# A change to a kernel

A Trainium2 kernel in raw Bass. Each change is traced through the code before it is run; then its result is given, and at the end why.

## The inputs

From the reference program:

~~~python
D_MODEL = 1024
BATCH = 1
SEQ = 512
DEPTH = 2
DEC_BATCH = 8
DEC_SEQ = 1
PAST_LEN = 256
PAGE_SIZE = 128
H_A = 4
DK_A = 128
DV_A = 128
RET_CHUNK = 128
ROPE_BASE = 10000.0
H_B = 4
DH_B = 64
DV_B = 2 * DH_B
Q_BLOCK = 128
N_BUCKETS = 32
MAX_DISTANCE = 128
H_C = 8
DH_C = 64
R_DECAY = 64
R_A = 64
R_V = 32
R_G = 160
LNX_EPS = 64e-5
W_AQ = H_A * DK_A
W_A = H_A * DV_A
W_BQK = H_B * 2 * DH_B
W_B = H_B * DV_B
W_C = H_C * DH_C
D_FF = 4 * D_MODEL
RET_COLS = 2 * W_AQ + 2 * W_A
DIFF_COLS = 2 * W_BQK + W_B
RWKV_COLS = 3 * W_C + R_DECAY + R_A + R_G
GATE_COLS = 3 * D_MODEL
IN_COLS = RET_COLS + DIFF_COLS + RWKV_COLS + GATE_COLS
EPS = 1e-6
kernel_name = 'hybrid_retention_diffattn_rwkv7_decoder_step'
~~~

The reference program's inputs, by name, type and shape:

~~~text
x_prompt: float32 [1, 512, 1024]
x_sample: float32 [8, 1, 1024]
c_prompt: float32 [1, 1024]
c_sample: float32 [8, 1024]
cache_k_diff: float32 [2, 20, 128, 4, 128]
cache_v_diff: float32 [2, 20, 128, 4, 128]
page_table: int32 [8, 2]
state_ret: float32 [2, 8, 4, 128, 128]
state_rwkv: float32 [2, 8, 8, 64, 64]
state_shift: float32 [2, 8, 1, 1824]
rel_bias: float32 [32, 4]
w_ada: float32 [2, 1024, 6144]
b_ada: float32 [2, 6144]
norm1: float32 [2, 1024]
norm2: float32 [2, 1024]
w_in: float32 [2, 1024, 8480]
qk_norm_q: float32 [2, 64]
qk_norm_k: float32 [2, 64]
lambda_q1: float32 [2, 64]
lambda_k1: float32 [2, 64]
lambda_q2: float32 [2, 64]
lambda_k2: float32 [2, 64]
subln_diff: float32 [2, 128]
mu_shift: float32 [2, 1824]
w0: float32 [2, 512]
w_decay_up: float32 [2, 64, 512]
a0: float32 [2, 512]
w_a_up: float32 [2, 64, 512]
w_g_up: float32 [2, 160, 512]
v0: float32 [1, 512]
w_v_down: float32 [1, 512, 32]
w_v_up: float32 [1, 32, 512]
k_k: float32 [2, 512]
k_a: float32 [2, 512]
r_k: float32 [2, 8, 64]
lnx_g: float32 [2, 512]
lnx_b: float32 [2, 512]
w_up_a: float32 [2, 512, 1024]
w_up_b: float32 [2, 512, 1024]
w_up_c: float32 [2, 512, 1024]
w_out: float32 [2, 1024, 1024]
w_ff1: float32 [2, 1024, 4096]
w_ff2: float32 [2, 4096, 1024]
~~~

## The kernel

This version passes the check below. Parts that the changes do not touch are left out, as marked.

~~~python
import math
from contextlib import ExitStack
import numpy as np
import concourse.bass as bass
from concourse import mybir
F32 = mybir.dt.float32
F32R = mybir.dt.float32r
I32 = mybir.dt.int32
ALU = mybir.AluOpType
ACT = mybir.ActivationFunctionType
AX = mybir.AxisListType
P = 128
# ... lines 13 to 15 left out
MT = SEQ // P
DEC = 8
T = SEQ + DEC
TH = T // 2
# ... lines 20 to 23 left out
HA, DA = 4, 128
HB, DB, DVB = 4, 64, 128
# ... lines 26 to 63 left out
def shape_constants():
# ... lines 65 to 83 left out
    before = same & (i[:, None] < i[None, :])
# ... lines 85 to 100 left out
    sc = DA ** -0.5
# ... lines 102 to 125 left out
    bb, hh, cc = r // 8, (r // 2) % 4, r % 2
# ... lines 127 to 136 left out
class Count:
    def __init__(self, sem):
        self.sem, self.base, self.i, self.per, self.j = sem, 0, None, 0, 0
    def next(self, by=1):
        self.j += by
        if self.i is None:
            self.base, self.j = self.base + self.j, 0
            return self.base
        return self.i * self.per + (self.base + self.j)
    def skip(self, n):
        assert self.i is None
        self.base += n
    def enter(self, i, per):
        self.i, self.per = i, per
    def leave(self, n):
        assert self.j == self.per, (self.j, self.per)
        self.base, self.i, self.j = self.base + n * self.per, None, 0
# ... lines 154 to 160 left out
def build(nc, a, consts, outs):
# ... lines 162 to 165 left out
    V, S, G, PE = nc.vector, nc.scalar, nc.gpsimd, nc.tensor
    with ExitStack() as ctx:
# ... lines 168 to 195 left out
        arena = sb("arena", AR)[:, :]
# ... lines 197 to 207 left out
        pb = [ctx.enter_context(nc.psum_tensor(f"pb{i}", [P, 512], F32))[:, :] for i in range(8)]
        def at(base, off, *dims):
            n = 1
            for d in dims:
                n *= d
            ap = base[:, off:off + n]
            if len(dims) == 2:
                return ap.rearrange("p (a b) -> p a b", a=dims[0])
            if len(dims) == 3:
                return ap.rearrange("p (a b c) -> p a b c", a=dims[0], b=dims[1])
            if len(dims) == 4:
                return ap.rearrange("p (a b c d) -> p a b c d", a=dims[0], b=dims[1], c=dims[2])
            return ap
        def C(name, *dims):
            return at(cst, COL[name][0], *(dims or (COL[name][1],)))
# ... lines 223 to 226 left out
        ident, ones, blk = C("ident"), C("ones"), C("blk")
        eps = small[:, 0:1]
        eps_ln = small[:, 1:2]
        lam = small[:, 2:3]
        def sem(name):
            return ctx.enter_context(nc.semaphore(name))
        sems = {n: sem(n) for n in (
            "split_high", "split_ready", "split_free", "y_split", "slot0_full", "slot1_full", "slot2_full", "slot3_full", "slot0_free", "slot1_free", "slot2_free", "slot3_free", "loaded", "states_loaded", "stored",
# ... lines 235 to 241 stand in the diff
        split_high, split_ready, split_free = sems["split_high"], sems["split_ready"], sems["split_free"]
        y_split_ready = sems["y_split"]
        loaded, stored = sems["loaded"], sems["stored"]
        states_loaded = sems["states_loaded"]
        dve_for_sp = sems["dve_for_sp"]
        page_full, page_free = [sems["page0_full"], sems["page1_full"]], sems["page_free"]
        scores_ready, scores_read, logits_ready = sems["scores_ready"], sems["scores_read"], sems["logits_ready"]
        exp_ready, weights_ready = sems["exp_ready"], sems["weights_ready"]
        turned, turned_read = sems["turned"], sems["turned_read"]
        values_ready, values_read = sems["values_ready"], sems["values_read"]
        slot_full = [sems[f"slot{n}_full"] for n in range(4)]
        slot_free = [sems[f"slot{n}_free"] for n in range(4)]
        def counts():
            c = {
                "split_high": Count(split_high), "split_ready": Count(split_ready), "split_free": Count(split_free),
                "pe_full": [Count(s) for s in slot_full], "sp_free": [Count(s) for s in slot_free],
                "dve_from_pe": Count(pe_for_dve), "pe_from_dve": Count(dve_for_pe),
                "act_from_pe": Count(pe_for_act), "pe_from_act": Count(act_for_pe),
                "act_from_dve": Count(dve_for_act), "dve_from_act": Count(act_for_dve),
                "dve": Chain(V, sems["dve_done"]), "act": Chain(S, sems["act_done"]),
                "loaded": Count(loaded), "stored": Count(stored),
                "sp_from_dve": Count(dve_for_sp),
            }
            return c
        def clear():
            with nc.Block() as block:
                @block.gpsimd
                def _(g):
                    for s in sems.values():
                        g.sem_clear(s)
        def mm(out, lhsT, rhs, start=True, stop=True):
            return PE.matmul(out, lhsT, rhs, start=start, stop=stop, skip_group_check=True)
        def tr(out, in_):
            return PE.transpose(out, in_, ident[0:in_.shape[0], 0:in_.shape[0]])
        def bc(ap, shape, *dims):
            for d in dims:
                ap = ap.unsqueeze(d)
            return ap.broadcast_to(shape)
        mult, add, sub, amax = ALU.mult, ALU.add, ALU.subtract, ALU.max
# ... lines 281 to 313 left out
        c["loaded"].skip(9 * 16)
        with nc.Block() as block:
# ... lines 316 to 320 left out
            def _(pe):
                for k in range(KD):
                    if k >= 4:
                        pe.wait_ge(dve_for_pe, c["pe_from_dve"].next())
# ... lines 325 to 327 left out
                pe.wait_ge(dve_for_pe, c["pe_from_dve"].next(5))
# ... lines 329 to 331 left out
                pe.wait_ge(dve_for_pe, c["pe_from_dve"].next())
# ... lines 333 to 340 left out
            def _(v):
                dv = c["dve"]
                for k in range(KD):
                    v.wait_ge(pe_for_dve, c["dve_from_pe"].next())
# ... lines 345 to 350 left out
                v.wait_ge(pe_for_dve, c["dve_from_pe"].next())
                dv(V.tensor_copy(csT.rearrange("p k s -> p (k s)"), pb[0][:, 0:72]))
                V.sem_inc(dve_for_pe, 1)
                v.wait_ge(pe_for_dve, c["dve_from_pe"].next())
# ... lines 355 to 358 left out
                V.sem_inc(dve_for_sp, 1)
            @block.sync
            def _(sp):
                sp.wait_ge(dve_for_sp, c["sp_from_dve"].next())
# ... lines 363 to 366 left out
        with nc.Fori(0, DEPTH) as l:
# ... lines 368 to 376 left out
            def load_w(sp, slot, src, k=8):
                sp.wait_ge(slot_free[slot], c["sp_free"][slot].next())
                n = src.shape[1]
                sp.dma_start(at(ring[slot], 0, k, 4096 // k)[:, :, 0:n],
                             src.rearrange("(k p) n -> p k n", p=P)).then_inc(slot_full[slot], 16)
            def load_w4(sp, slot, src):
                sp.wait_ge(slot_free[slot], c["sp_free"][slot].next())
                sp.dma_start(at(ring[slot], 0, 4, 512), src.rearrange("(k p) n -> p k n", p=P)).then_inc(slot_full[slot], 16)
# ... lines 385 to 419 left out
            with nc.Block() as block:
                @block.sync
                def _(sp):
                    n = 0
                    for name in PROW:
                        r0, nr = PROW[name]
                        if name == "v0":
                            src = a["v0"].rearrange("o (r c) -> (o r) c", c=P)
                        elif name == "mu":
                            mu = L("mu_shift")
                            sp.dma_start(arena[r0 + 14:r0 + 15, 0:32], mu[14 * P:RW].rearrange("(o c) -> o c", o=1)).then_inc(loaded, 16)
                            src = mu[0:14 * P].rearrange("(r c) -> r c", c=P)
                            n += 1
                        elif name == "r_k":
                            src = L("r_k").rearrange("(r h) d -> r (h d)", h=2)
                        else:
                            src = L(name).rearrange("(r c) -> r c", c=P)
                        sp.dma_start(arena[r0:r0 + src.shape[0], 0:P], src).then_inc(loaded, 16)
# ... lines 438 to 450 left out
            with nc.Block() as block:
# ... lines 452 to 455 left out
                def _(v):
                    dv = c["dve"]
                    v.wait_ge(pe_for_dve, c["dve_from_pe"].next())
# ... lines 459 to 477 left out
            with nc.Block() as block:
# ... lines 479 to 491 left out
                def _(pe):
                    for i in range(3):
                        for s in range(5):
# ... lines 495 to 500 left out
                            if s:
                                pe.wait_ge(dve_for_pe, c["pe_from_dve"].next())
# ... lines 503 to 506 left out
                def _(v):
                    with v.Fori(0, 3) as i:
                        c["dve_from_pe"].enter(i, 8)
                        c["dve"].enter(i, 8)
                        for s in range(5):
                            if s < 4:
                                v.wait_ge(pe_for_dve, c["dve_from_pe"].next())
# ... lines 514 to 516 left out
                            if s:
                                v.wait_ge(pe_for_dve, c["dve_from_pe"].next())
# ... lines 519 to 524 left out
            def norm_stage(gain, shift0, scale0, spill):
                with nc.Block() as block:
                    ht = at(arena, 4160, KD, T)
                    @block.vector
                    def _(v):
# ... lines 530 to 535 left out
                        dv(V.tensor_scalar(coef, modT[:, scale0:scale0 + KD, :], 1.0, None, add))
                        dv(V.tensor_tensor(coef, coef, bc(PR(gain), [P, KD, 9], 2), mult))
                        v.wait_ge(act_for_dve, c["dve_from_act"].next())
                        dv(V.reciprocal(rstd, rstd))
                        for part in range(2):
                            ks = slice(4 * part, 4 * part + 4)
                            dv(V.tensor_tensor(ht[:, ks], xT[:, ks], bc(rstd, [P, 4, T], 1), mult))
                            for k in range(4 * part, 4 * part + 4):
                                V.tensor_scalar(ht[:, k, 0:SEQ], ht[:, k, 0:SEQ], coef[:, k, 0:1],
                                                modT[:, shift0 + k, 0:1], mult, add)
                            dv(V.tensor_tensor(ht[:, ks, SEQ:T], ht[:, ks, SEQ:T], coef[:, ks, 1:9], mult))
                            dv(V.tensor_tensor(ht[:, ks, SEQ:T], ht[:, ks, SEQ:T],
                                               modT[:, shift0 + 4 * part:shift0 + 4 * part + 4, 1:9], add))
                            V.sem_inc(dve_for_act, 1)
                        for part in range(2):
                            ks = slice(4 * part, 4 * part + 4)
# ... lines 552 to 554 left out
                    def _(pe):
                        sq = at(arena, 0, KD, T)
                        for k in range(KD):
                            if k % 4 == 0:
                                pe.wait_ge(dve_for_pe, c["pe_from_dve"].next())
# ... lines 560 to 564 left out
                    def _(s):
# ... lines 566 to 570 left out
                        for part in range(2):
                            ks = slice(4 * part, 4 * part + 4)
# ... lines 573 to 575 left out
                    if spill:
                        @block.sync
                        def _(sp):
                            sp.dma_start(x_spill, x_raw).then_inc(stored, 16)
                            sp.wait_ge(stored, c["stored"].next(16))
            norm_stage("norm1", 0, 8, True)
            def token_major(col0, n_blocks):
                with nc.Block() as block:
# ... lines 584 to 588 left out
                    def _(pe):
                        for n in range(2 * n_blocks):
# ... lines 591 to 593 left out
                            for m in range(5):
                                if u == 0:
                                    pe.wait_ge(act_for_pe, c["pe_from_act"].next())
                                for k in range(4):
                                    tk = slice((4 * u + k) * T + m * P, (4 * u + k) * T + (m + 1) * P)
                                    for x, (h, w) in enumerate(((0, wh), (1, wh), (0, wl))):
# ... lines 600 to 605 left out
                        c["pe_from_act"].skip(5)
# ... lines 607 to 618 left out
                                c["act"](S.activation(arena[0:r, (b * 5 + m) * 512:(b * 5 + m + 1) * 512],
                                                      pb[m][0:r, :], ACT.Copy))
                                S.sem_inc(act_for_pe, 1)
                            if b + 1 < n_blocks:
                                split_hi(s, w_split, 2 * b + 3, (b + 1) % 2, 1, first=False)
                    @block.vector
                    def _(v):
                        for n in range(2 * n_blocks):
# ... lines 627 to 646 stand in the diff
            rot = [at(arena, 10240, 5, 512), at(arena, 12800, 5, 512)]
            qkT = at(arena, 0, 8, T)
            with nc.Block() as block:
                pe_part, dve_part = heads_to_columns(None, rot, qkT)
# ... lines 651 to 657 stand in the diff
                @block.vector
                def _(v):
                    dv = c["dve"]
                    tmp = at(arena, 15360, 5, HA, 64)
                    for n, (cn, sn) in enumerate((("cosq", "sinq"), ("cosk", "sink"))):
                        x = at(arena, n * 2560, 20, 2, 64).rearrange("p (m h) t d -> p m h t d", m=5)
                        o = at(arena, 10240 + n * 2560, 20, 2, 64).rearrange("p (m h) t d -> p m h t d", m=5)
                        cs = bc(C(cn, 5, 64), [P, 5, HA, 64], 2)
                        sn_ = bc(C(sn, 5, 64), [P, 5, HA, 64], 2)
                        x1, x2, o1, o2 = x[:, :, :, 0, :], x[:, :, :, 1, :], o[:, :, :, 0, :], o[:, :, :, 1, :]
                        dv(V.tensor_tensor(o1, x1, cs, mult))
                        dv(V.tensor_tensor(tmp, x2, sn_, mult))
                        dv(V.tensor_tensor(o1, o1, tmp, sub))
                        dv(V.tensor_tensor(o2, x1, sn_, mult))
                        dv(V.tensor_tensor(tmp, x2, cs, mult))
                        dv(V.tensor_tensor(o2, o2, tmp, add))
                    dve_part(v)
                    kt = at(arena, 12800, MT, HA, P)
                    dv(V.tensor_tensor(kt, kt, bc(C("tail"), [P, MT, HA, P], 1, 3), mult))
# ... lines 677 to 706 stand in the diff
                    V.sem_inc(dve_for_pe, 1)
                    v.wait_ge(pe_for_dve, c["dve_from_pe"].next())
                    dv(V.tensor_copy(oa[0:DEC, MT, :], pb[1][0:DEC, :]))
                @block.tensor
# ... lines 711 to 737 stand in the diff
                                   qkT[:, h, SEQ + b:SEQ + b + 1])
                    t.then_inc(pe_for_dve, 1)
                    pe.wait_ge(dve_for_pe, c["pe_from_dve"].next())
                    for h in range(HA):
                        t = tr(pb[1][0:DEC, h * P:(h + 1) * P], od[:, h, :])
                    t.then_inc(pe_for_dve, 1)
                @block.sync
                def _(sp):
                    sr = L("state_ret").rearrange("b h d e -> d b h e")
                    so = Lo(ret_s).rearrange("b h d e -> d b h e")
                    for b in range(DEC):
# ... lines 749 to 758 stand in the diff
                dv(V.tensor_reduce(ms, sq.rearrange("p m (g d) -> p (m g) d", d=width), AX.X, add))
                V.sem_inc(dve_for_act, 1)
                v.wait_ge(act_for_dve, c["dve_from_act"].next())
                dv(V.reciprocal(ms, ms))
                og = o.rearrange("p m (g d) -> p (m g) d", d=width)
                dv(V.tensor_tensor(og, og, bc(ms, [P, groups, width], 2), mult))
            def act_root(s, ms, width):
                s.wait_ge(dve_for_act, c["act_from_dve"].next())
                c["act"](S.activation(ms, ms, ACT.Sqrt, bias=eps, scale=1.0 / width))
                S.sem_inc(act_for_dve, 1)
            with nc.Block() as block:
                oa = at(x_raw, 0, 5, 512)
                sg = at(arena, 10240, 5, 512)
                sq = at(arena, 12800, 5, 512)
                ms = small[:, 160:180]
                pe_part, dve_part = heads_to_columns(None, [oa], yT)
# ... lines 775 to 780 stand in the diff
                    act_root(s, ms, DA)
                @block.vector
                def _(v):
                    dv = c["dve"]
                    head_rms(v, dv, oa, sq, ms, 20, DA)
                    dv(V.tensor_tensor(sg, sg, Z(3), mult))
                    dv(V.tensor_tensor(oa, oa, sg, mult))
                    dve_part(v)
                @block.tensor
# ... lines 790 to 792 left out
            zq, zk, zv = Z(0), Z(1), Z(2)
            qkT2 = at(arena, 10240, 8, T)
            biasT = at(arena, 14912, HB, SEQ)
            with nc.Block() as block:
                sq = at(arena, 7680, 5, 512)
                ms = [small[:, 160:200], small[:, 200:240]]
                pe_part, dve_part = heads_to_columns(None, [zq, zk], qkT2)
                @block.vector
                def _(v):
                    dv = c["dve"]
                    dv(V.tensor_scalar(BR("qn"), BR("qn"), DB ** -0.5, None, mult))
                    for n, (z, g) in enumerate(((zq, "qn"), (zk, "kn"))):
                        head_rms(v, dv, z, sq, ms[n], 40, DB)
                        zg = z.rearrange("p m (g d) -> p (m g) d", d=DB)
                        dv(V.tensor_tensor(zg, zg, bc(BR(g), [P, 40, DB], 1), mult))
                    V.sem_inc(dve_for_sp, 1)
# ... lines 809 to 817 left out
                def _(sp):
# ... lines 819 to 821 left out
                    sp.wait_ge(dve_for_sp, c["sp_from_dve"].next())
                    for z, op, os in ((zk, k_p, k_s), (zv, v_p, v_s)):
                        sp.dma_start(Lo(op).rearrange("o (m p) h d -> p (o m) (h d)", p=P), z[:, 0:MT, :]).then_inc(stored, 16)
                        sp.dma_start(Lo(os).rearrange("b o h d -> b (o h d)"), z[0:DEC, MT, :]).then_inc(stored, 16)
                    sp.wait_ge(stored, c["stored"].next(64))
            ob = at(arena, 0, 5, 512)
            with nc.Block() as block:
# ... lines 829 to 832 left out
                units = [(h, qb) for h in range(HB) for qb in range(MT)]
                NU = len(units)
# ... lines 835 to 837 left out
                def _(v):
                    dv = c["dve"]
                    for n in range(NU + 1):
                        if n < NU:
                            h, qb = units[n]
                            kw = (qb + 1) * P
# ... lines 844 to 847 left out
                            for cc in range(2):
                                V.tensor_tensor(sn[:, cc, 0:kw], pb[2 * (n % 2) + cc][:, 0:kw], biasT[:, h, SEQ - kw:SEQ],
                                                add).then_inc(scores_read, 1)
                            v.wait_ge(scores_read, 2 * (n + 1))
                            dv(V.tensor_reduce(t8[:, 0:2], sn[:, :, 0:kw], AX.X, amax))
                            V.tensor_scalar(t8[:, 2:4], t8[:, 0:2], -1.0, None, mult).then_inc(logits_ready, 1)
                        if n:
                            h, qb = units[n - 1]
                            kw = (qb + 1) * P
# ... lines 857 to 860 left out
                            dv(V.tensor_scalar(pn[:, 1, 0:kw], pn[:, 1, 0:kw], t8[:, 7:8], None, mult))
                            if n >= 3:
                                v.wait_ge(turned, n - 2)
                            V.scalar_tensor_tensor(aw[(n - 1) % 2][:, 0:kw], pn[:, 0, 0:kw], t8[:, 6:7], pn[:, 1, 0:kw],
# ... lines 865 to 867 left out
                def _(s):
                    for n in range(NU + 2):
                        if n < NU:
                            kw = (units[n][1] + 1) * P
# ... lines 872 to 874 left out
                            for cc in range(2):
                                t = S.activation(p_[:, n % 2, cc, 0:kw], s_[:, n % 2, cc, 0:kw], ACT.Exp,
                                                 bias=st8(n)[:, 2 + cc:3 + cc], accum_out=st8(n)[:, 4 + cc:5 + cc])
                            t.then_inc(exp_ready, 1)
                        if 1 <= n <= NU:
                            qb = units[n - 1][1]
                            s.wait_ge(turned, n)
                            if n >= 3:
                                s.wait_ge(values_ready, n - 2)
                            S.activation(aT[(n - 1) % 2][:, 0:qb + 1, :], at(pb[4 + (n - 1) % 2], 0, MT, P)[:, 0:qb + 1, :],
                                         ACT.Copy).then_inc(turned_read, 1)
                        if n >= 2:
                            h, qb = units[n - 2]
                            s.wait_ge(values_ready, n - 1)
                            S.activation(ob[:, qb, h * P:(h + 1) * P], pb[6 + n % 2][:, 0:P], ACT.Copy)\
# ... lines 890 to 904 stand in the diff
                            pe.wait_ge(weights_ready, n)
                            if n >= 3:
                                pe.wait_ge(turned_read, n - 2)
                            for kb in range(qb + 1):
                                t = tr(pb[4 + (n - 1) % 2][:, kb * P:(kb + 1) * P], aw[(n - 1) % 2][:, kb * P:(kb + 1) * P])
                            t.then_inc(turned, 1)
                        if n >= 2:
                            h, qb = units[n - 2]
                            pe.wait_ge(turned_read, n - 1)
                            if n >= 4:
                                pe.wait_ge(values_read, n - 3)
                            for kb in range(qb + 1):
                                t = mm(pb[6 + n % 2][:, 0:P], aT[n % 2][:, kb, :], zv[:, kb, h * P:(h + 1) * P],
                                       start=(kb == 0), stop=(kb == qb))
                            t.then_inc(values_ready, 1)
            with nc.Block() as block:
# ... lines 921 to 934 left out
                def _(sp):
                    n = 0
                    for src in (a["cache_k_diff"], a["cache_v_diff"]):
                        for b in range(DEC):
                            if n >= 2:
                                sp.wait_ge(page_free, n - 1)
                            for g in range(NPG):
                                pid = sp.value_load(pages[0:1, b * NPG + g:b * NPG + g + 1], min_val=0,
                                                    max_val=a["cache_k_diff"].shape[1] - 1)
                                sp.dma_start(pg[b % 2][:, g, :], src[bass.ds(l, 1), bass.ds(pid, 1)]
# ... lines 945 to 947 left out
                def _(v):
# ... lines 949 to 951 left out
                    for b in range(DEC):
                        v.wait_ge(pe_for_dve, c["dve_from_pe"].next())
                        v.wait_ge(page_full[b % 2], 32 * (b // 2 + 1))
                        dv(V.tensor_tensor(prod, pg[b % 2], bc(pb[b % 2], [P, NPG, 512], 1), mult))
                        dv(V.tensor_reduce(scr[:, :, b, :], prod.rearrange("p g (x d) -> p g x d", d=DB), AX.X, add))
                        V.sem_inc(page_free, 1)
                        V.sem_inc(dve_for_pe, 1)
                    for g in range(NPG):
                        sg_ = scr[:, g].rearrange("p b (h c) -> p b h c", c=2)
                        dv(V.tensor_tensor(sg_, sg_, bc(biasD[:, g, :], [P, DEC, HB, 2], 1, 3), add))
                    dv(V.tensor_tensor(prod[0:DEC, 0, :], zqd[0:DEC, :], zk[0:DEC, MT, :], mult))
                    dv(V.tensor_reduce(own, prod[0:DEC, 0, :].rearrange("p (x d) -> p x d", d=DB), AX.X, add))
                    ow = own.rearrange("p (h c) -> p h c", c=2)
                    dv(V.tensor_tensor(ow, ow, bc(bias0[0:DEC], [DEC, HB, 2], 2), add))
                    dv(V.tensor_tensor(sown[0:DEC], bc(own, [DEC, DEC, 8], 1), bc(ident[0:DEC, 0:DEC], [DEC, DEC, 8], 2), mult))
                    V.sem_inc(dve_for_pe, 1)
                    v.wait_ge(pe_for_dve, c["dve_from_pe"].next())
# ... lines 969 to 975 left out
                    dv(V.tensor_scalar(comb[0:64], C("c1")[0:64], lam[0:64], None, mult))
                    dv(V.tensor_tensor(comb[0:64], C("c0")[0:64], comb[0:64], sub))
                    dv(V.tensor_scalar(comb2[0:64], comb[0:64], srow[0:64, PAST:PAST + 1], None, mult))
                    V.sem_inc(dve_for_pe, 1)
                    v.wait_ge(pe_for_dve, c["dve_from_pe"].next())
# ... lines 981 to 983 left out
                    for b in range(DEC):
                        v.wait_ge(pe_for_dve, c["dve_from_pe"].next())
# ... lines 986 to 988 left out
                    v.wait_ge(pe_for_dve, c["dve_from_pe"].next())
# ... lines 990 to 997 left out
                def _(pe):
                    pe.wait_ge(dve_for_pe, c["pe_from_dve"].next())
                    for b in range(DEC):
                        if b >= 2:
                            pe.wait_ge(dve_for_pe, c["pe_from_dve"].next())
                        mm(pb[b % 2], ident[0:DEC, b:b + 1].broadcast_to([DEC, P]), zqd[0:DEC, :]).then_inc(pe_for_dve, 1)
                    pe.wait_ge(dve_for_pe, c["pe_from_dve"].next(3))
# ... lines 1005 to 1008 left out
                    pe.wait_ge(dve_for_pe, c["pe_from_dve"].next())
                    for g in range(NPG):
                        mm(pb[1][:, g * 32:(g + 1) * 32], srow[0:64, g * P:(g + 1) * P], comb[0:64])
                    mm(pb[1][0:DEC, 64:96], C("selb")[0:64], comb2[0:64]).then_inc(pe_for_dve, 1)
                    pe.wait_ge(dve_for_pe, c["pe_from_dve"].next())
# ... lines 1014 to 1023 left out
                    pe.wait_ge(dve_for_pe, c["pe_from_dve"].next())
# ... lines 1025 to 1105 left out
            with nc.Block() as block:
                @block.sync
                def _(sp):
# ... lines 1109 to 1121 left out
                    sp.wait_ge(dve_for_sp, c["sp_from_dve"].next())
                    sp.dma_start(Lo(shift_p).rearrange("b o c -> b (o c)"), last_rows[0:1, 0:RW]).then_inc(stored, 16)
                    sp.dma_start(Lo(shift_s).rearrange("b o c -> b (o c)"), last_rows[1:9, 0:RW]).then_inc(stored, 16)
                    sp.wait_ge(dve_for_sp, c["sp_from_dve"].next())
                    sp.dma_start(v_spill, arena[:, 15600:15600 + HP * T]).then_inc(stored, 16)
                    sp.wait_ge(stored, c["stored"].next(48))
                @block.tensor
                def _(pe):
                    credit = c["pe_from_act"]
                    pe.wait_ge(loaded, c["loaded"].base + 128)
# ... lines 1132 to 1149 left out
                    pe.wait_ge(dve_for_pe, c["pe_from_dve"].next())
# ... lines 1151 to 1155 left out
                    pe.wait_ge(dve_for_pe, c["pe_from_dve"].next())
# ... lines 1157 to 1165 left out
                    pe.wait_ge(dve_for_pe, c["pe_from_dve"].next())
# ... lines 1167 to 1172 left out
                    pe.wait_ge(dve_for_pe, c["pe_from_dve"].next())
# ... lines 1174 to 1178 left out
                def _(s):
                    ac = c["act"]
                    def tiles(dst, fn, name=None):
                        for ct in range(HP):
                            s.wait_ge(pe_for_act, c["act_from_pe"].next())
                            for half in range(2):
                                hs = slice(half * TH, (half + 1) * TH)
# ... lines 1186 to 1218 left out
                def _(v):
# ... lines 1220 to 1229 left out
                    v.wait_ge(pe_for_dve, c["dve_from_pe"].next())
# ... lines 1231 to 1238 left out
                    V.sem_inc(dve_for_sp, 1)
# ... lines 1240 to 1254 left out
                    v.wait_ge(loaded, c["loaded"].base + 128)
                    dv(V.tensor_tensor(y3, y3, v_, sub))
                    dv(V.scalar_tensor_tensor(vkeep, y3, vm, v_, mult, add))
                    V.sem_inc(dve_for_sp, 1)
# ... lines 1259 to 1291 left out
                    v.wait_ge(pe_for_dve, c["dve_from_pe"].next())
# ... lines 1293 to 1300 left out
                    v.wait_ge(pe_for_dve, c["dve_from_pe"].next())
# ... lines 1302 to 1312 left out
            with nc.Block() as block:
# ... lines 1314 to 1318 left out
                def _(sp):
                    so = Lo(rwkv_s).rearrange("b (q g) i j -> g i b q j", g=2)
                    sp.wait_ge(dve_for_sp, c["sp_from_dve"].next())
                    for g in range(2):
                        for b in range(DEC):
                            sp.dma_start(so[g, :, b], ds_[g * 64:(g + 1) * 64, b]).then_inc(stored, 16)
                @block.tensor
                def _(pe):
                    def turn_tile(n):
                        src, first, dst = turns[n]
# ... lines 1329 to 1334 left out
                    for b in range(DEC):
                        if b >= 2:
                            pe.wait_ge(dve_for_pe, c["pe_from_dve"].next())
# ... lines 1338 to 1347 left out
                    pe.wait_ge(dve_for_pe, c["pe_from_dve"].next(3))
# ... lines 1349 to 1367 left out
                def _(v):
# ... lines 1369 to 1371 left out
                    for b in range(DEC):
# ... lines 1373 to 1376 left out
                        v.wait_ge(pe_for_dve, c["dve_from_pe"].next())
# ... lines 1378 to 1389 left out
                    V.sem_inc(dve_for_sp, 1)
                    v.wait_ge(pe_for_dve, c["dve_from_pe"].next())
# ... lines 1392 to 1401 left out
            with nc.Block() as block:
                @block.tensor
                def _(pe):
                    turn = c["pe_from_dve"]
                    for m in range(MT):
                        tok = slice(m * P, (m + 1) * P)
# ... lines 1408 to 1417 left out
                        for lv in range(6):
# ... lines 1419 to 1424 left out
                            for g in range(2):
                                pe.wait_ge(dve_for_pe, turn.next())
                                for hp in range(HP):
                                    hs = slice(hp * P, (hp + 1) * P)
# ... lines 1429 to 1432 left out
                        for cc in range(2):
# ... lines 1434 to 1447 left out
                            for hp in range(HP):
                                hs = slice(hp * P, (hp + 1) * P)
# ... lines 1450 to 1466 left out
                def _(v):
                    dv = c["dve"]
                    done = c["dve_from_pe"]
                    v.wait_ge(stored, states_stored)
# ... lines 1471 to 1508 left out
                    V.sem_inc(dve_for_sp, 1)
# ... lines 1510 to 1517 left out
                def _(sp):
                    sp.wait_ge(dve_for_sp, c["sp_from_dve"].next())
                    o = Lo(rwkv_p).rearrange("o (q g) i j -> g i (o q) j", g=2)
                    for g in range(2):
                        sp.dma_start(o[g], at(arena, 7264, HP, P)[g * 64:(g + 1) * 64, :, g * 64:(g + 1) * 64]).then_inc(stored, 16)
                    sp.wait_ge(stored, c["stored"].next(32))
            with nc.Block() as block:
# ... lines 1525 to 1545 left out
                def _(v):
# ... lines 1547 to 1563 left out
                    v.wait_ge(pe_for_dve, c["dve_from_pe"].next())
# ... lines 1565 to 1572 left out
            with nc.Block() as block:
# ... lines 1574 to 1615 left out
                def _(v):
# ... lines 1617 to 1626 left out
                    for q in range(6):
# ... lines 1628 to 1631 left out
                        for ct in range(4):
# ... lines 1633 to 1636 left out
                            v.wait_ge(pe_for_dve, c["dve_from_pe"].next())
                            for half in range(2):
                                hs = slice(half * TH, (half + 1) * TH)
# ... lines 1640 to 1657 left out
            with nc.Block() as block:
# ... lines 1659 to 1664 left out
                def _(pe):
                    for n in range(4):
                        if n < 2:
                            pe.wait_ge(dve_for_pe, c["pe_from_dve"].next())
# ... lines 1669 to 1683 left out
                def _(v):
# ... lines 1685 to 1693 left out
                    for b in range(2):
                        for ct in range(4):
                            v.wait_ge(pe_for_dve, c["dve_from_pe"].next())
# ... lines 1697 to 1752 left out
            with nc.Block() as block:
# ... lines 1754 to 1778 left out
                def _(v):
# ... lines 1780 to 1782 left out
                    for og in range(2):
                        for ct in range(4):
                            v.wait_ge(pe_for_dve, c["dve_from_pe"].next())
# ... lines 1786 to 1793 left out
        with nc.Block() as block:
            @block.tensor
            def _(pe):
                for m in range(5):
                    if m >= 3:
                        pe.wait_ge(dve_for_pe, c["pe_from_dve"].next())
# ... lines 1800 to 1804 left out
            def _(v):
                for m in range(5):
                    r = P if m < MT else DEC
                    v.wait_ge(pe_for_dve, c["dve_from_pe"].next())
# ... lines 1809 to 1811 left out
                    V.sem_inc(dve_for_sp, 1)
            @block.sync
            def _(sp):
                for m in range(5):
                    sp.wait_ge(dve_for_sp, c["sp_from_dve"].next())
                    if m < MT:
                        sp.dma_start(y_p[0, m * P:(m + 1) * P, :], arena[:, m * D:(m + 1) * D]).then_inc(stored, 16)
                    else:
                        sp.dma_start(y_s.rearrange("b o d -> b (o d)"), arena[0:DEC, m * D:(m + 1) * D]).then_inc(stored, 16)
                sp.wait_ge(stored, c["stored"].next(80))
# ... lines 1822 to 1847 left out
~~~

## The check

Each version is built for the chip and then run in the instruction-level simulator with its race detector on. The run must end, and the outputs must be finite and agree with the reference within bounds. A version can fail by a data race, a semaphore race, a deadlock, NaN or inf, wrong values, a read of memory that it has not written, or a refusal by the build. The simulator fills memory that was never written with NaN and refuses most reads of bytes that still belong to an earlier tile.

## Change 1, to the kernel above

~~~diff
--- before.py
+++ after.py
@@ -235,7 +235,8 @@
             "pe_for_dve", "dve_for_pe", "pe_for_act", "act_for_pe", "dve_for_act", "act_for_dve",
             "dve_done", "act_done", "dve_for_sp", "page0_full", "page1_full", "page_free",
             "scores_ready", "scores_read", "logits_ready", "exp_ready", "weights_ready", "turned", "turned_read",
-            "values_ready", "values_read")}
+            "values_ready", "values_read", "chunk_scores", "chunk_weighted", "decode_added")}
+        chunk_scores, chunk_weighted, decode_added = sems["chunk_scores"], sems["chunk_weighted"], sems["decode_added"]
         pe_for_dve, dve_for_pe = sems["pe_for_dve"], sems["dve_for_pe"]
         pe_for_act, act_for_pe = sems["pe_for_act"], sems["act_for_pe"]
         dve_for_act, act_for_dve = sems["dve_for_act"], sems["act_for_dve"]
@@ -627,20 +628,24 @@
                             split_lo(v, w_split, n, n // 2 % 2, n % 2, last=(n % 2 == 1))
             def heads_to_columns(block_fns, srcs, dst, heads=4, m_tiles=5):
                 def pe_part(pe):
+                    pe.wait_ge(dve_for_pe, c["pe_from_dve"].next())
                     for n, src in enumerate(srcs):
-                        pe.wait_ge(dve_for_pe, c["pe_from_dve"].next())
                         for h in range(heads):
+                            if n:
+                                pe.wait_ge(dve_for_pe, c["pe_from_dve"].next())
                             for m in range(MT):
                                 tr(pb[h][:, m * P:(m + 1) * P], src[:, m, h * P:(h + 1) * P])
                             t = tr(pb[4 + h][:, 0:DEC], src[0:DEC, MT, h * P:(h + 1) * P])
-                        t.then_inc(pe_for_dve, 1)
+                            t.then_inc(pe_for_dve, 1)
                 def dve_part(v):
-                    for n, src in enumerate(srcs):
-                        V.sem_inc(dve_for_pe, 1)
-                        v.wait_ge(pe_for_dve, c["dve_from_pe"].next())
+                    V.sem_inc(dve_for_pe, 1)
+                    for n in range(len(srcs)):
                         for h in range(heads):
+                            v.wait_ge(pe_for_dve, c["dve_from_pe"].next())
                             V.tensor_copy(dst[:, 4 * n + h, 0:SEQ], pb[h])
                             c["dve"](V.tensor_copy(dst[:, 4 * n + h, SEQ:T], pb[4 + h][:, 0:DEC]))
+                            if n < len(srcs) - 1:
+                                V.sem_inc(dve_for_pe, 1)
                 return pe_part, dve_part
             token_major(RET0, 4)
             Z = lambda b: at(arena, b * 2560, 5, 512)
@@ -651,7 +656,7 @@
                 vmask = at(ring[0], 0, DEC, 512)
                 dstate = at(y_raw, 4 * T, 2, 4, HA, P)
                 qc = at(arena, 10240, HA, SEQ)
-                sc = at(arena, 15360, HA, P)
+                sc = [at(arena, 15360, HA, P), at(arena, 16896, HA, P)]
                 st = at(arena, 15872, HA, P)
                 od = at(arena, 16384, HA, DEC)
                 oa = at(x_raw, 0, 5, 512)
@@ -677,30 +682,29 @@
                     q4 = at(arena, 0, HA, T)[:, :, 0:SEQ].rearrange("p h (n i) -> p h n i", n=MT)
                     dv(V.tensor_tensor(qc.rearrange("p h (n i) -> p h n i", n=MT), q4,
                                        bc(C("cross", HA, P), [P, HA, MT, P], 2), mult))
+                    dv(V.tensor_tensor(vmask[0:DEC], bc(Z(2)[0:DEC, MT, :], [DEC, DEC, 512], 1),
+                                       bc(ident[0:DEC, 0:DEC], [DEC, DEC, 512], 2), mult))
                     V.sem_inc(dve_for_pe, 1)
                     for n in range(MT):
+                        v.wait_ge(chunk_scores, n + 1)
+                        V.tensor_tensor(sc[n % 2], at(pb[3 * (n % 2)], 0, HA, P), C("inner", HA, P), mult)\
+                         .then_inc(chunk_weighted, 1)
                         v.wait_ge(pe_for_dve, c["dve_from_pe"].next())
-                        dv(V.tensor_tensor(sc, at(pb[0], 0, HA, P), C("inner", HA, P), mult))
-                        V.sem_inc(dve_for_pe, 1)
-                        v.wait_ge(pe_for_dve, c["dve_from_pe"].next())
-                        dv(V.tensor_copy(oa[:, n, :], pb[1]))
+                        V.tensor_copy(oa[:, n, :], pb[1])
                         if n == 0:
                             dv(V.tensor_copy(st, at(pb[2], 0, HA, P)))
                         else:
                             dv(V.tensor_tensor(st, st, bc(C("chunk"), [P, HA, P], 2), mult))
                             dv(V.tensor_tensor(st, st, at(pb[2], 0, HA, P), add))
                         V.sem_inc(dve_for_pe, 1)
-                    V.sem_inc(dve_for_sp, 1)
-                    dv(V.tensor_tensor(vmask[0:DEC], bc(Z(2)[0:DEC, MT, :], [DEC, DEC, 512], 1),
-                                       bc(ident[0:DEC, 0:DEC], [DEC, DEC, 512], 2), mult))
-                    V.sem_inc(dve_for_pe, 1)
-                    v.wait_ge(loaded, c["loaded"].base + 16 * DEC)
-                    for hf in range(2):
+                        if n == 0:
+                            v.wait_ge(loaded, c["loaded"].base + 16 * DEC)
                         v.wait_ge(pe_for_dve, c["dve_from_pe"].next())
-                        for h in range(HA):
-                            dv(V.scalar_tensor_tensor(dstate[:, hf, :, h, :], dstate[:, hf, :, h, :],
-                                                      C("gamma")[:, h:h + 1], at(pb[4 * hf + h], 0, 4, P), mult, add))
-                    V.sem_inc(dve_for_pe, 1)
+                        for h in range(2 * (n % 2), 2 * (n % 2) + 2):
+                            V.scalar_tensor_tensor(dstate[:, n // 2, :, h, :], dstate[:, n // 2, :, h, :],
+                                                   C("gamma")[:, h:h + 1], at(pb[4 + h], 0, 4, P), mult, add)\
+                             .then_inc(decode_added, 1)
+                    v.wait_ge(decode_added, 2 * MT)
                     V.sem_inc(dve_for_sp, 1)
                     v.wait_ge(pe_for_dve, c["dve_from_pe"].next())
                     dv(V.tensor_copy(od, at(pb[0], 0, HA, DEC)))
@@ -711,27 +715,35 @@
                 def _(pe):
                     pe_part(pe)
                     pe.wait_ge(dve_for_pe, c["pe_from_dve"].next())
-                    for n in range(MT):
+                    for n in range(-1, MT):
+                        if n + 1 < MT:
+                            tok = slice((n + 1) * P, (n + 2) * P)
+                            if n >= 1:
+                                pe.wait_ge(chunk_weighted, n)
+                            for h in range(HA):
+                                t = mm(pb[3 * ((n + 1) % 2)][:, h * P:(h + 1) * P], qkT[:, 4 + h, tok], qkT[:, h, tok])
+                            t.then_inc(chunk_scores, 1)
+                        if n < 0:
+                            continue
                         tok = slice(n * P, (n + 1) * P)
-                        for h in range(HA):
-                            t = mm(pb[0][:, h * P:(h + 1) * P], qkT[:, 4 + h, tok], qkT[:, h, tok])
-                        t.then_inc(pe_for_dve, 1)
-                        pe.wait_ge(dve_for_pe, c["pe_from_dve"].next())
+                        pe.wait_ge(chunk_weighted, n + 1)
+                        if n:
+                            pe.wait_ge(dve_for_pe, c["pe_from_dve"].next())
                         for h in range(HA):
                             hs = slice(h * P, (h + 1) * P)
-                            mm(pb[1][:, hs], sc[:, h, :], Z(2)[:, n, hs], stop=(n == 0))
+                            mm(pb[1][:, hs], sc[n % 2][:, h, :], Z(2)[:, n, hs], stop=(n == 0))
                             if n:
                                 mm(pb[1][:, hs], qc[:, h, tok], st[:, h, :], start=False)
                             t = mm(pb[2][:, hs], rot[1][:, n, hs], Z(2)[:, n, hs])
                         t.then_inc(pe_for_dve, 1)
-                        pe.wait_ge(dve_for_pe, c["pe_from_dve"].next())
-                    pe.wait_ge(dve_for_pe, c["pe_from_dve"].next())
-                    for hf in range(2):
-                        for h in range(HA):
+                        if n >= 2:
+                            pe.wait_ge(decode_added, 2 * (n - 1))
+                        for h in range(2 * (n % 2), 2 * (n % 2) + 2):
                             hs = slice(h * P, (h + 1) * P)
-                            t = mm(pb[4 * hf + h], rot[1][0:DEC, MT, hs], vmask[0:DEC, 4 * hf:4 * hf + 4, hs])
+                            t = mm(pb[4 + h], rot[1][0:DEC, MT, hs], vmask[0:DEC, 4 * (n // 2):4 * (n // 2) + 4, hs])
                         t.then_inc(pe_for_dve, 1)
-                    pe.wait_ge(dve_for_pe, c["pe_from_dve"].next())
+                    pe.wait_ge(decode_added, 2 * MT)
+                    c["pe_from_dve"].skip(1)
                     for b in range(DEC):
                         for h in range(HA):
                             t = mm(pb[0][:, h * DEC + b:h * DEC + b + 1], dstate[:, b // 4, b % 4, h, :],
@@ -749,10 +761,8 @@
                         sp.dma_start(dstate[:, b // 4, b % 4], sr[:, b]).then_inc(loaded, 16)
                     sp.wait_ge(dve_for_sp, c["sp_from_dve"].next())
                     sp.dma_start(Lo(ret_p).rearrange("o h d e -> d (o h) e"), st).then_inc(stored, 16)
-                    sp.wait_ge(dve_for_sp, c["sp_from_dve"].next())
                     for b in range(DEC):
                         sp.dma_start(so[:, b], dstate[:, b // 4, b % 4]).then_inc(stored, 16)
-                    sp.wait_ge(stored, c["stored"].next(16 + 16 * DEC))
             c["loaded"].skip(16 * DEC)
             def head_rms(v, dv, o, sq, ms, groups, width):
                 dv(V.tensor_tensor(sq, o, o, mult))
@@ -775,6 +785,7 @@
                 @block.sync
                 def _(sp):
                     prefetch(sp, w_in[:, DIFF0:DIFF0 + 512], w_in[:, DIFF0 + 512:DIFF0 + 1024])
+                    sp.wait_ge(stored, c["stored"].next(16 + 16 * DEC))
                 @block.scalar
                 def _(s):
                     c["act"](S.activation(sg, Z(3), ACT.Sigmoid))
@@ -890,15 +901,15 @@
                              .then_inc(values_read, 1)
                 @block.tensor
                 def _(pe):
-                    for n in range(NU + 2):
-                        if n < NU:
-                            h, qb = units[n]
+                    for n in range(-1, NU + 2):
+                        if n + 1 < NU:
+                            h, qb = units[n + 1]
                             kw = (qb + 1) * P
-                            if n >= 2:
-                                pe.wait_ge(scores_read, 2 * (n - 1))
+                            if n >= 1:
+                                pe.wait_ge(scores_read, 2 * n)
                             for cc in range(2):
                                 r = slice(cc * DB, (cc + 1) * DB)
-                                t = mm(pb[2 * (n % 2) + cc][:, 0:kw], qkT2[r, h, qb * P:(qb + 1) * P], qkT2[r, 4 + h, 0:kw])
+                                t = mm(pb[2 * ((n + 1) % 2) + cc][:, 0:kw], qkT2[r, h, qb * P:(qb + 1) * P], qkT2[r, 4 + h, 0:kw])
                             t.then_inc(scores_ready, 1)
                         if 1 <= n <= NU:
                             qb = units[n - 1][1]
~~~

### Trace

1. Hunks in order.
 - Three semaphores, `chunk_scores`, `chunk_weighted` and `decode_added`, join `sems`.
 - `heads_to_columns` hands over per head instead of per source (banks `pb[h]`, `pb[4+h]`; counts `pe_for_dve`, `dve_for_pe`).
 - `sc` becomes two tiles, at arena 15360 and 16896.
 - Retention DVE: `vmask` is built earlier, and the decode update is folded into the chunk loop. One `dve_for_sp` increment goes.
 - Retention PE: scores run one chunk ahead into `pb[0]`/`pb[3]`, and decode products use `pb[4+h]`.
 - Retention SP: one `dve_for_sp` wait goes, and the wait for `stored` moves to the next block.
 - Differential attention PE: scores run one unit ahead.

2. Semaphores: do the absolute counts survive two layers? `clear()` iterates over `sems.values()`, so any call covers the new names. Its call sites are left out. The attention block already waits on absolute values inside `Fori(0, DEPTH)`, such as `v.wait_ge(scores_read, 2 * (n + 1))`, on semaphores of the same dictionary. A reset confined to some of them is not shown. The printed lines show no fault.

3. `heads_to_columns` with two sources. DVE increments `dve_for_pe` once at the start, then once per head for n=0, making 5. PE waits once at the start and once per head at n=1, making 5. PE increments `pe_for_dve` 8 times and DVE waits 8 times. With one source there is 1 increment against 1 wait, and 4 against 4.

 At n=1, h=0, PE's wait is met by the increment after the copies from `pb[0]` and `pb[4]`. The second copy goes through the chain, and VectorE is strict FIFO by the Trainium skill's TensorE page, so the first copy is behind it. While PE fills `pb[0]`/`pb[4]`, DVE may read `pb[1]`/`pb[5]`, which are other banks.

4. Can an early copy overwrite a source that PE still reads? Call one: sources 10240..15360, destination 0..4160, disjoint. Call two: source `x_raw`, destination `yT`, whose definition is left out. Call three: sources 0..5120, destination 10240..14400, disjoint. After call one, `kt` changes `rot[1]` in place and `qc` covers `rot[0]`. Both follow DVE's eighth wait, met by PE's last transpose, and matmuls complete in program order. Closed for the printed addresses.

5. Space and overlap for `sc[1]`: 16896..17408. `od` is 16384..16416, `st` is 15872..16384, and `tmp` ends at 16640. The passing code slices `arena[:, 15600:15600 + HP * T]`, with four head pairs up to 17680, so 17408 lies inside the arena.

6. `vmask` moves up. It reads `Z(2)[0:DEC, MT, :]` (5120..7680), untouched by `qkT` (0..4160), and writes `ring[0]`. The printed SP code of this block loads only `dstate`, so no weight load into `ring[0]` is seen here. The chained write precedes the increment on which PE waits before the loop.

7. Chunk loop by hand.
 - PE n=-1: scores 0 into `pb[0]`, `chunk_scores`=1.
 - PE n=0: scores 1 into `pb[3]`, count 2. It waits `chunk_weighted`>=1, writes `pb[1]`/`pb[2]` and increments, then writes decode heads 0 and 1 to `pb[4]`, `pb[5]` and increments.
 - DVE n=0: waits `chunk_scores`>=1, writes `sc[0]`, waits, copies `pb[1]` and `pb[2]`, increments `dve_for_pe`, waits for `loaded` and for the decode products, then does two updates, `decode_added`=2.
 - PE n=1: `chunk_weighted`>=1 allows `pb[0]` to be rewritten with scores 2. It then waits `chunk_weighted`>=2 and the increment of chunk 0. DVE can weight chunk 1 because scores 1 was issued earlier. No cycle.
 - PE n=2: `chunk_weighted`>=2 frees `pb[3]` for scores 3. Before decode, `decode_added`>=2 frees `pb[4]`, `pb[5]`.
 - PE n=3: no scores, and `decode_added`>=4 frees `pb[6]`, `pb[7]`.
 The waits cover every bank reuse.

8. `sc[n % 2]` reuse: DVE writes chunk 2 into `sc[0]` after its wait for chunk 0's main products, the last readers. `st` is changed at n only after the `pe_for_dve` wait that follows PE's reads of it. PE reads the new `st` only after the next `dve_for_pe` wait. The `oa` copy without a chain is behind the chained `st` operations in FIFO order.

9. Decode coverage: n=0 half 0 heads 0,1; n=1 half 0 heads 2,3; n=2 and n=3 the same for half 1. PE uses `vmask[0:DEC, 4 * (n // 2):4 * (n // 2) + 4, hs]`, 4x128=512 columns, one bank. DVE uses `dstate[:, n // 2, :, h, :]` with the same h. All 8 pairs are met once, so `2 * MT`=8 is exact.

10. `dve_for_pe` after `dve_part`: increments 1+4+1 (the last after `od`)=6. PE: 1, then 3 at n=1..3, `skip(1)`, then 1 before transposing `od`, 6 in all. The skipped increment precedes `decode_added`=8 on DVE. `pe_for_dve`: 8 increments against 8 waits in the loop, then the two tail pairs. The final `pb[0]` write follows `decode_added`>=8, hence the read of chunk 2's scores; DVE reads `pb[0]` no more until `od`.

11. SP: one increment of `dve_for_sp` against one wait, after `v.wait_ge(decode_added, 2 * MT)` and all chained `st` writes. Both stores then read finished data.

12. The stores may now run into the next block. Their sources are `st` (15872..16384) and `dstate` (`y_raw` 2080..6176). That block writes `sg` 10240..12800, `sq` 12800..15360, `oa` in `x_raw`, `small`, prefetched ring slots, and four heads of `yT`. Does `yT` touch `dstate`? Its address is left out. `dstate` starts at `4 * T`, exactly past four heads if `yT` starts at 0 of `y_raw`; nothing printed contradicts this. The SP wait sits in that block, before `biasT` (14912..16960) can cover `st` in a later one. The stored total, 16+128, is unchanged.

13. Attention PE: n=-1 writes unit 0 to `pb[0]`,`pb[1]`; n=0 writes unit 1 to `pb[2]`,`pb[3]`. At n=1, unit 2 rewrites `pb[0]`,`pb[1]` after `scores_read`>=2, both reads of unit 0. At n=7, unit 8 waits for 14, which covers unit 6. At n=14, unit 15 waits for 28, unit 13 included. For n=15..17 no scores are issued.

14. Can the lookahead deadlock? At PE n, `scores_read`>=2n needs DVE to reach unit n-1, whose scores came at PE n-2. DVE's earlier waits on `turned` refer to units already transposed. `weights_ready`>=n needs DVE iteration n, whose scores came at PE n-1. ACT's waits on `turned` and `values_ready` keep their indices, and PE meets them in order. `sn` and `p_` reuse is governed by DVE and ACT only. The two row halves write different banks.

15. Weighing: the riskiest access is the `stored` DMA of `dstate` left in flight beside the `yT` copies. The offset `4 * T` separates them, and `sp.wait_ge(stored, c["stored"].next(16 + 16 * DEC))` in the next block ends it. Remaining doubt lies in left-out lines: the calls of `clear()` and the place of `yT`. No printed line yields a fault, so the forecast is a pass.

Verdict before the run: it passes the check (chance of passing: 88 in 100).

### Result

The version passed the check.

## Why change 1 passed

A near version failed with a data race:

~~~text
RaceCondition: Single-core race (core 0)
WRITE(arena) without proper synchronization with prior op READ(arena) which is PE instruction #840, but this WRITE is only synchronized with PE instructions through #839.
Prior Instruction I-1932 :  PE Matmult wait:S[dve_for_pe]>=25 out=[dt.float32@pb1_set:[[512, 8], [1, 128]]] in=[dt.float32@cst_set:[[4324, 128], [1, 128]], dt.float32@arena_set+16384:[[18688, 128], [1, 8]]] start_tensor_calc=True stop_tensor_calc=True is_transpose=True tile_size=(128, 32) tile_position=(0, 0) 
[cut]
~~~

From that version to this one:

~~~diff
--- before.py
+++ after.py
@@ -706,6 +706,4 @@
                              .then_inc(decode_added, 1)
                     v.wait_ge(decode_added, 2 * MT)
-                    V.sem_inc(dve_for_sp, 1)
-                    V.sem_inc(dve_for_pe, 1)
                     V.sem_inc(dve_for_sp, 1)
                     v.wait_ge(pe_for_dve, c["dve_from_pe"].next())
~~~

The tightest place is the hand-over of `od` to PE. After `dve_part`, DVE increments `dve_for_pe` once after `vmask`, four times in the chunk loop and once after `dv(V.tensor_copy(od, ...))`: 6. PE waits once before its loop and three times at n=1..3. It then counts the fourth loop increment with `c["pe_from_dve"].skip(1)`, and its last wait asks for the sixth. Because `pe.wait_ge(decode_added, 2 * MT)` already covers the decode updates, no further `dve_for_pe` increment is needed.

The near version kept `V.sem_inc(dve_for_pe, 1)` after `v.wait_ge(decode_added, 2 * MT)`. That made 7, so the extra one was the sixth and released PE's transposes before the copy into `od`. The message shows such a transpose: `wait:S[dve_for_pe]>=25`, reading `arena_set+16384`, the address of `od`, and writing `pb1_set`. The unordered WRITE is cut off. It is likely the copy into `od`, ordered only after the preceding `pb[0]` matmuls, which fits "only synchronized with PE instructions through #839".

The deciding rule comes from the code: `Count` computes fixed cumulative targets, so each increment ahead of a later `next()` wait on the same semaphore must be counted exactly once, by `next()` or by `skip`. The near version's spare `dve_for_sp` increment would also run one ahead of later SP waits; that effect was not run separately.

The trace in hindsight. The forecast was right. Step 10 decided it: 6 increments of `dve_for_pe` against 1 + 3 + `skip(1)` + 1, with 8 against 8 for `pe_for_dve` in the loop. Step 11 pairs the single `dve_for_sp` increment with the single wait. Step 9's total of 8 for `decode_added` recounts correctly.

No step's conclusion is false, but steps 3 and 8 word the queue order backwards: the unchained copy from `pb[h]` and the unchained copy into `oa` are issued ahead of the chained operations, not behind them, and by FIFO order the later chained operations cover them.

Step 2 rested on left-out `clear()` calls, and step 12 on the left-out address of `yT`. Step 8 leaned on the body of `Chain`, also left out. The pass settles these for the simulator's check, not for the chip.

To carry over. When a change moves a hand-over from a cumulative semaphore to a dedicated one, recount every increment, wait and `skip` left on the old one. A single spare increment can release the next wait before its producer has written.
